# A change to a kernel

A Trainium2 kernel in raw Bass. Each change is traced through the code before it is run; then its result is given, and at the end why.

## The inputs

From the reference program:

~~~python
D_MODEL = 1024
BATCH = 1
SEQ = 1024
DEPTH = 2
GRID_W = 64
CTX_LEN = 256
RET_HEADS = 8
RET_DK = 64
RET_DV = 64
QK_WIDTH = RET_HEADS * RET_DK
RET_WIDTH = RET_HEADS * RET_DV
CONV_CH = 512
CONV_WIDTH = 31
MIX_WIDTH = RET_WIDTH + CONV_CH
D_FF = 4 * D_MODEL
CHUNK = 128
ROPE_BASE = 10000.0
LN_EPS = 1e-5
DEEPNORM_ALPHA = (2 * DEPTH) ** 0.25
DEEPNORM_BETA = (8 * DEPTH) ** -0.25
Q_OFF = 0
K_OFF = Q_OFF + QK_WIDTH
V_OFF = K_OFF + QK_WIDTH
G_OFF = V_OFF + RET_WIDTH
A_OFF = G_OFF + RET_WIDTH
B_OFF = A_OFF + CONV_CH
IN_WIDTH = B_OFF + CONV_CH
kernel_name = 'hybrid_retention_conformer_dit'
_drawn_inputs = setup_inputs
def setup_inputs(seed: int = 0) -> dict:
    key = jax.random.key(seed)
    ks = jax.random.split(key, 22)
    f32 = jnp.float32
    def nrm(k, shape, s):
        return jax.random.normal(k, shape, f32) * s
    base_rate = jnp.log(-jnp.log1p(-(2.0 ** (-5.0 - jnp.arange(RET_HEADS, dtype=f32)))))
    v_scale = jnp.ones((IN_WIDTH,), f32).at[V_OFF:G_OFF].set(DEEPNORM_BETA)
    return {
        'x': nrm(ks[0], (BATCH, SEQ, D_MODEL), 1.0),
        'c': nrm(ks[1], (BATCH, D_MODEL), 1.0),
        'ctx': nrm(ks[2], (BATCH, CTX_LEN, D_MODEL), 1.0),
        'c_ctx': nrm(ks[3], (D_MODEL,), 1.0),
        'w_ada': nrm(ks[4], (DEPTH, D_MODEL, 6 * D_MODEL), 0.5 * D_MODEL ** -0.5),
        'b_ada': nrm(ks[5], (DEPTH, 6 * D_MODEL), 0.01),
        'w_in': nrm(ks[6], (DEPTH, D_MODEL, IN_WIDTH), D_MODEL ** -0.5) * v_scale,
        'ret_log_rate_fwd': base_rate + nrm(ks[7], (DEPTH, RET_HEADS), 0.1),
        'ret_log_rate_bwd': base_rate + nrm(ks[8], (DEPTH, RET_HEADS), 0.1),
        'ret_gn_w': 1.0 + nrm(ks[9], (DEPTH, RET_WIDTH), 0.02),
        'ret_gn_b': nrm(ks[10], (DEPTH, RET_WIDTH), 0.02),
        'conv_w': nrm(ks[11], (DEPTH, CONV_WIDTH, CONV_CH), CONV_WIDTH ** -0.5),
        'conv_b': nrm(ks[12], (DEPTH, CONV_CH), 0.02),
        'conv_ln_w': 1.0 + nrm(ks[13], (DEPTH, CONV_CH), 0.02),
        'conv_ln_b': nrm(ks[14], (DEPTH, CONV_CH), 0.02),
        'w_out': nrm(ks[15], (DEPTH, MIX_WIDTH, D_MODEL), DEEPNORM_BETA * MIX_WIDTH ** -0.5),
        'ln1_w': 1.0 + nrm(ks[16], (DEPTH, D_MODEL), 0.02),
        'ln1_b': nrm(ks[17], (DEPTH, D_MODEL), 0.02),
        'w_ff1': nrm(ks[18], (DEPTH, D_MODEL, D_FF), D_MODEL ** -0.5),
        'w_ff2': nrm(ks[19], (DEPTH, D_FF, D_MODEL), DEEPNORM_BETA * D_FF ** -0.5),
        'ln2_w': 1.0 + nrm(ks[20], (DEPTH, D_MODEL), 0.02),
        'ln2_b': nrm(ks[21], (DEPTH, D_MODEL), 0.02),
    }
def setup_inputs(seed=0):
    import zlib
    import numpy as np
    out = dict(_drawn_inputs(seed))
    spreads = {}
    factors = {'b_ada': 6.312,
     'ret_log_rate_fwd': 22.648,
     'ret_log_rate_bwd': 22.712,
     'ret_gn_w': 41.925,
     'ret_gn_b': 41.938,
     'conv_b': 8.0,
     'conv_ln_w': 34.129,
     'conv_ln_b': 34.402}
    for name, (base, spread) in spreads.items():
        noise = np.random.default_rng([zlib.crc32(name.encode()), seed]).standard_normal(out[name].shape)
        drawn = base * np.exp(spread * noise) if base else spread * noise
        out[name] = jnp.asarray(drawn.astype(out[name].dtype))
    for name, factor in factors.items():
        out[name] = (out[name] * factor).astype(out[name].dtype)
    return out
~~~

## The kernel

This version passes the check below. Parts that the changes do not touch are left out, as marked.

~~~python
from contextlib import ExitStack
import numpy as np
import concourse.bass as bass
from concourse import mybir
from concourse.alu_op_type import AluOpType as ALU
F32 = mybir.dt.float32
F32R = mybir.dt.float32r
ACT = mybir.ActivationFunctionType
AX = mybir.AxisListType
P = 128
D = 1024
KT = D // P
DEPTH = 2
CTX_TILES, LAT_TILES = 2, 8
NT = CTX_TILES + LAT_TILES
NTOK = NT * P
HEADS, DK = 8, 64
PAIRS = HEADS // 2
CONV = 512
TAPS = 31
REACH = TAPS // 2
FF = 4 * D
IN_WIDTH = 6 * 512
GRID_W = 64
EPS = 1e-5
ALPHA = float((2 * DEPTH) ** 0.25)
K_SCALE = DK ** -0.5
UNIT = 1024
BLK = 256
NBLK = FF // BLK
RING = 6
IN_UNITS, OUT_UNITS = 24, 8
LAYER_UNITS = IN_UNITS + OUT_UNITS + 4 * NBLK
UT = REACH + CTX_TILES * P + 2 * REACH + LAT_TILES * P + REACH
def tiles_of(layer):
    return list(range(0 if layer < DEPTH - 1 else CTX_TILES, NT))
def chunks_of(layer):
    lat = [(CTX_TILES, 4), (CTX_TILES + 4, 4)]
    return ([(0, CTX_TILES)] if layer < DEPTH - 1 else []) + lat
GROUPS = [("AB", 0), ("AB", 1), ("Q", 0), ("AB", 2), ("Q", 1), ("AB", 3), ("Q", 2), ("Q", 3)]
UNIT_OF = {group: sum(2 if kind == "AB" else 4 for kind, _ in GROUPS[:i]) for i, group in enumerate(GROUPS)}
PROJ_BANKS = 3
ADA_BUFS = 4
ADA_FIRST, ADA_TAIL = 12, 6
ADA_LATE = 2
def conv_chain(layer):
    lat = len(chunks_of(layer)) - 2
    return [(tap, lat + r) for tap in range(TAPS) for r in range(2)] + [(tap, r) for r in range(lat) for tap in range(TAPS)]
def mix_in_plan(layer):
    tiles = tiles_of(layer)
    runs = len(chunks_of(layer))
    steps = []
    for kind, i in GROUPS:
        if kind == "AB":
            steps += [(half, i, r) for r in range(runs) for half in "BA"]
        else:
            steps += [(kind, i, t) for t in range(NT)]
    def last_step(u):
        group = max((g for g in GROUPS if UNIT_OF[g] <= u), key=UNIT_OF.get)
        kind = group[0] if group[0] == "Q" else "BA"[u - UNIT_OF[group]]
        return max(n for n, st in enumerate(steps) if st[:2] == (kind, group[1]))
    loads = [(u, 0 if u < RING else last_step(u - RING)) for u in range(4, IN_UNITS + 4)]
    chain = conv_chain(layer)
    group_end = {last_step(UNIT_OF[g] + (1 if g[0] == "AB" else 3)) for g in GROUPS}
    plan, evacs, posts, ready = [], list(range(len(steps))), [i for i, st in enumerate(steps) if st[0] == "Q"], []
    scored, valued, scanned, evac_at, taps = set(), set(), set(), {}, []
    n = 0
    ada = [(g, half) for g in range(ADA_FIRST + ADA_TAIL * layer, ADA_FIRST + ADA_TAIL * (layer + 1) - ADA_LATE) for half in range(2)]
    rows = []
    while n < len(steps) or posts or len(valued) < PAIRS * len(tiles) or ada or rows:
        if n < len(steps):
            plan.append(("proj", n))
            for k in range(2 if n in group_end else 1):
                if loads and loads[0][1] <= n:
                    plan.append(("load", loads.pop(0)[0]))
            if steps[n][:2] == GROUPS[-1] and steps[n][2] in (5, 9):
                plan += [("ada_load", g, 4 if steps[n][2] == 5 else 8) for g, half in ada[:2 * ADA_BUFS] if half and g % ADA_BUFS // 2 == (steps[n][2] == 9)]
            if n == len(steps) - 1:
# ... lines 79 to 107 left out
            if kind == "Q" and p and t in tiles and (p - 1, t) not in valued:
# ... lines 109 to 160 left out
    hidden, shares = 2 * runs * NBLK, 2 * n * NBLK
# ... lines 162 to 188 left out
def build(nc, x, c, ctx, c_ctx, w_ada, b_ada, w_in, rate_f, rate_b, gn_w, gn_b, conv_w, conv_b,
          cln_w, cln_b, w_out, ln1_w, ln1_b, w_ff1, w_ff2, ln2_w, ln2_b, const_cols, const_rope, out):
    es = ExitStack()
    with es:
        es.enter_context(nc.allow_non_contiguous_dma(reason="small per-channel columns"))
        def sb(name, shape, dt=F32):
            return es.enter_context(nc.sbuf_tensor(name, shape, dt))
        def sem(name):
            return es.enter_context(nc.semaphore(name))
        ada_d = nc.dram_tensor("ada_rows", (DEPTH, 2, 6 * D), F32, kind="Internal").ap()
        o_d = nc.dram_tensor("retention_rows", (DEPTH, NTOK, 512), F32, kind="Internal").ap()
        g_d = nc.dram_tensor("gate_rows", (DEPTH, NTOK, 512), F32, kind="Internal").ap()
        cv_d = nc.dram_tensor("conv_columns", (DEPTH, 4, P, NTOK), F32, kind="Internal").ap()
        x_d = nc.dram_tensor("residual_rows", (LAT_TILES * P, D), F32, kind="Internal").ap()
        with nc.sbuf_tensor("plain_words", [P, 2, KT, NTOK], F32) as plain:
# ... lines 204 to 211 left out
        KEEP, Y_SIZE = 656, 6400
        WORK = KEEP + NT * D + Y_SIZE
# ... lines 214 to 216 left out
            def take(*shape):
                n = int(np.prod(shape))
                piece = work[:, state[0]:state[0] + n]
                state[0] += n
                assert state[0] <= limit, (state[0], limit)
                if len(shape) == 2:
                    piece = piece.rearrange("p (a b) -> p a b", b=shape[1])
                elif len(shape) == 3:
                    piece = piece.rearrange("p (a b c) -> p a b c", b=shape[1], c=shape[2])
                return piece
# ... lines 227 to 246 left out
        XA = KEEP
        YA = XA + NT * D
        X = work[:, XA:YA].rearrange("p (t d) -> p t d", d=D)
# ... lines 250 to 290 left out
        banks = [es.enter_context(nc.psum_tensor(f"bank{i}", [P, 512], F32)) for i in range(8)]
# ... lines 292 to 305 left out
        S = {name: sem(name) for name in counts}
        S.update({name: [sem(f"{name}{i}") for i in range(2)] for name in pairs})
        def counted_before(l):
            base = {name: 0 for name in S}
            for before in range(l):
                for part in layer_counts(before):
                    for name, count in part.items():
                        base[name] += count
            return base
        BEFORE = [counted_before(l) for l in range(DEPTH)]
        PLANS = [mix_in_plan(l) for l in range(DEPTH)]
        def group_of_unit(u):
            return max((g for g in GROUPS if UNIT_OF[g] <= u), key=UNIT_OF.get)
        def unit_parts(l, u):
            if u < IN_UNITS:
                kind, i = group = group_of_unit(u)
                if kind == "AB":
                    at = (5, 4)[u - UNIT_OF[group]] * 512 + i * P
                    return [(slice(0, UNIT), w_in[l, :, at:at + P].rearrange("(k p) n -> p k n", p=P))]
                parts = []
                for kk in range(2):
                    k = 2 * (u - UNIT_OF[group]) + kk
                    w = w_in[l, k * P:(k + 1) * P, :]
                    src = w[:, 0:4 * 512].rearrange("p (s c) -> p s c", s=4)[:, :, i * P:(i + 1) * P]
                    parts.append((slice(kk * 512, kk * 512 + 512), src))
                return parts
            u -= IN_UNITS
            if u < OUT_UNITS:
                k = 2 * (u % 4)
                src = w_out[l, k * P:(k + 2) * P, (u // 4) * 512:(u // 4 + 1) * 512]
                return [(slice(0, UNIT), src.rearrange("(k p) n -> p k n", p=P))]
            u -= OUT_UNITS
            return mlp_unit_parts(l, u // 4, u % 4)
        def mlp_unit_parts(l, b, s):
            if s < 2:
                src = w_ff1[l, :, bass.ds(b * BLK + s * P, P)].rearrange("(k p) n -> p k n", p=P)
            else:
                src = w_ff2[l, bass.ds(b * BLK + (s - 2) * P, P), :]
            return [(slice(0, UNIT), src)]
        def fetch(act, parity, parts):
            for cols, src in parts:
                dst = raw[:, parity, cols]
                if len(src.shape) == 3:
                    dst = dst.rearrange("p (a b) -> p a b", b=src.shape[2])
                act.dma_start(dst, src).then_inc(raw_in[parity], 32 // len(parts))
        def slot(s, part):
            if s < 4:
                return (w_hi, w_lo)[part][:, s, :]
            return (h_hi, h_lo)[part][:, :, :].rearrange("p a b -> p (a b)")[:, (s - 4) * UNIT:(s - 3) * UNIT]
        def mlp_slot(place):
            return (place + 2) % 4
        def slot_of(u):
            return u % RING if u < IN_UNITS + OUT_UNITS else mlp_slot(u - IN_UNITS - OUT_UNITS)
        def unit_released(eng, l, u):
            s0 = BEFORE[l]
            if u < IN_UNITS:
# ... lines 362 to 365 left out
                else:
                    last_use = ("Q" if kind == "Q" else "BA"[part], i)
                    eng.wait_ge(S["proj_done"], s0["proj_done"] + 1 + max(n for n, st in enumerate(PLANS[l][0]) if st[:2] == last_use))
            else:
                g, part = (u - IN_UNITS) // 4, u % 4
# ... lines 371 to 374 left out
        def slot_free(eng, l, u):
            n_in = IN_UNITS + OUT_UNITS
            if u < RING:
                if l:
                    eng.wait_ge(S["y_done"], BEFORE[l - 1]["y_done"] + 2 * len(tiles_of(l - 1)) * NBLK)
            elif u < n_in:
                unit_released(eng, l, u - RING)
            else:
                unit_released(eng, l, {0: n_in - 6, 1: n_in - 5, 2: n_in - 2, 3: n_in - 1}[u - n_in])
        def split_high(act, l, u, following):
            un = l * LAYER_UNITS + u
            act.wait_ge(raw_in[un % 2], 32 * (un // 2 + 1))
            slot_free(act, l, u)
            nc.scalar.activation(slot(slot_of(u), 0), raw[:, un % 2, :], ACT.Copy).then_inc(w_high, 1)
            if following is not None:
                if un:
                    act.wait_ge(w_ready, un)
                fetch(act, (un + 1) % 2, unit_parts(*following))
        def next_unit(l, u):
            if u + 1 < LAYER_UNITS:
                return (l, u + 1)
            return (l + 1, 0) if l + 1 < DEPTH else None
        def split_low(pool, l, u):
            un = l * LAYER_UNITS + u
            pool.wait_ge(w_high, un + 1)
            s = slot_of(u)
            nc.gpsimd.tensor_tensor(slot(s, 1), raw[:, un % 2, :], slot(s, 0).bitcast(F32), ALU.subtract).then_inc(w_ready, 1)
        def three_passes(out_ps, hi, lo, whi, wlo, first, last):
            nc.tensor.matmul(out_ps, hi, whi, start=first, stop=False)
            nc.tensor.matmul(out_ps, hi, wlo, start=False, stop=False)
            return nc.tensor.matmul(out_ps, lo, whi, start=False, stop=last)
# ... lines 406 to 418 left out
        def in_chunks(l, which):
            chunks = [(0, CTX_TILES)] + chunks_of(DEPTH - 1) if which == 0 else chunks_of(l)
            return [(t0, n, k) for t0, n in chunks for k in range(KT)]
        N_IN0 = len(in_chunks(0, 0))
        def share_bank(l, i):
            order = (6, 2, 3, 4, 5) if 2 * len(tiles_of(l)) % 5 == 0 else (2, 3, 4, 5)
            return banks[order[i % len(order)]]
        def share_banks(l):
            return 5 if 2 * len(tiles_of(l)) % 5 == 0 else 4
        def tr_bank(which, j):
            return banks[((6, 7), (6, 7, 4, 5))[which][j % (4 if which else 2)]]
        def by_vector(ln, j):
            return j % 2 == 1
        def beside_ln1(l):
            T, k, turns = tiles_of(l), 0, []
            items = in_chunks(l, 1)
            for turn in range(len(T) + 2):
                turns.append([])
                room = 8 if turn <= len(T) else KT * CTX_TILES * 2
                while k < len(items) - KT and T.index(items[k][0] + items[k][1] - 1) + 4 <= turn and sum(items[i][1] for i in turns[-1]) < room:
                    turns[-1].append(k)
                    k += 1
            assert k == len(items) - KT
            return turns
        def ada_bank(g):
            return banks[g % 2 + (6 if g < ADA_FIRST or g % ADA_TAIL >= ADA_TAIL - ADA_LATE else 0)][0:2, :].rearrange("p (a n) -> p a n", a=2)
        def ada_load(eng, g):
            l, j, buf = g // 12, g % 12, g % ADA_BUFS
            eng.dma_start(ada_w[buf], w_ada[l, :, j * 512:(j + 1) * 512].rearrange("(k p) n -> p k n", p=P)).then_inc(adaw_in[buf], 16)
        def ada_bias_load(eng, g):
            l, j, buf = g // 12, g % 12, g % ADA_BUFS
            eng.dma_start(ada_b[buf], b_ada[l, j * 512:(j + 1) * 512].partition_broadcast(2).rearrange("p (a n) -> p a n", a=2)).then_inc(adaw_in[buf], 16)
        def ada_products(pe, g, half):
            if half == 0:
                pe.wait_ge(adaw_in[g % ADA_BUFS], 32 * (g // ADA_BUFS + 1))
                if g >= 2:
                    pe.wait_ge(ada_row, g - 1)
            for k in range(4 * half, 4 * half + 4):
                mm = nc.tensor.matmul(ada_bank(g), cond_s[:, k, :], ada_w[g % ADA_BUFS][:, k, :].rearrange("p (a n) -> p a n", a=2),
                                      start=k == 0, stop=k == KT - 1)
            if half:
                mm.then_inc(ada_done, 1)
        def cond_of(t):
            return 1 if t < CTX_TILES else 0
        def ln_source_ready(eng, l, which, t_last):
            if which:
                eng.wait_ge(S["ln1_done"], BEFORE[l]["ln1_done"] + tiles_of(l).index(t_last) + 1)
            elif l:
                eng.wait_ge(S["ln2_done"], BEFORE[l - 1]["ln2_done"] + tiles_of(l - 1).index(t_last) + 1)
            else:
                eng.wait_ge(S["x_in"], BEFORE[0]["x_in"] + 32)
        def conv_ranges(l):
            lat = 2 * REACH + CTX_TILES * P
            runs = [(CTX_TILES * P, 512, lat), (CTX_TILES * P + 512, 512, lat + 512)]
            return ([(0, CTX_TILES * P, 0)] if l < DEPTH - 1 else []) + runs
        def has_query(l, t):
            return t in tiles_of(l)
        def queries_before(l, q):
            return sum(has_query(l, i % NT) for i in range(q))
        def row_of(l, p, t):
            T = tiles_of(l)
            return p * len(T) + T.index(t)
        block = es.enter_context(nc.Block())
        @block.sync
        def _(sp):
# ... lines 484 to 487 left out
            def ada_store(g):
                sp.wait_ge(ada_row, g + 1)
                l, j = g // 12, g % 12
                sp.dma_start(ada_d[l, :, j * 512:(j + 1) * 512].rearrange("c (a n) -> c a n", a=2), ada_o[g % 2]).then_inc(ada_st[g % 2], 16)
            def ada_stored(groups):
                for par in range(2):
                    sp.wait_ge(ada_st[par], 16 * (groups // 2))
            def modulation(l, which, done):
                for i, sec in enumerate((0, 1, 3, 4)[2 * which:2 * which + 2]):
                    for cd in range(2):
                        sp.dma_start(modc[:, 2 * which + i, cd, :], ada_d[l, cd, sec * D:(sec + 1) * D].rearrange("(k p) -> p k", p=P)).then_inc(done, 16)
            def small_loads(l):
                for d, rate in enumerate((rate_f, rate_b)):
                    sp.dma_start(decay[:, d, :], rate[l].partition_broadcast(P)).then_inc(S["small_in"], 16)
                modulation(l, 0, S["small_in"])
                sp.dma_start(cb, conv_b[l].rearrange("(k p) -> p k", p=P)).then_inc(S["conv_in"], 16)
                for ct in range(4):
                    sp.dma_start(cw[:, ct, :], conv_w[l, :, ct * P:(ct + 1) * P].rearrange("w p -> p w")).then_inc(S["conv_in"], 16)
# ... lines 506 to 518 left out
            for l in range(DEPTH):
# ... lines 520 to 523 left out
                else:
                    for i, (t0, nt) in enumerate(chunks_of(DEPTH - 1)):
                        ln_source_ready(sp, l, 0, t0 + nt - 1)
                        rows_at = slice((t0 - CTX_TILES) * P, (t0 - CTX_TILES + nt) * P)
                        sp.dma_start(x_d[rows_at, :].rearrange("(t p) d -> p t d", p=P), X[:, t0:t0 + nt, :]).then_inc(x_st, 16)
                sp.wait_ge(S["split_in"], s0["split_in"] + N_IN0)
                if l:
# ... lines 531 to 535 left out
                R = len(conv_ranges(l))
# ... lines 537 to 562 left out
                def residual(j):
                    t = T[j]
                    sp.wait_ge(S["mixtr_done"], s0["mixtr_done"] + j + 1)
                    if j >= 2:
                        sp.wait_ge(S["z_read"], s0["z_read"] + j - 1)
                    if l:
                        src = x_d[(t - CTX_TILES) * P:(t - CTX_TILES + 1) * P, :]
                    elif t < CTX_TILES:
                        src = ctx[0, t * P:(t + 1) * P, :]
                    else:
                        src = x[0, (t - CTX_TILES) * P:(t - CTX_TILES + 1) * P, :]
                    sp.dma_start(X[:, t, :], src).then_inc(S["res_in"][j % 2], 16)
# ... lines 575 to 601 left out
                for cd in range(2):
                    sp.dma_start(gate2[:, cd, :], ada_d[l, cd, 5 * D:6 * D].partition_broadcast(P)).then_inc(S["gate2_in"], 16)
                sp.wait_ge(S["h_split"], s0["h_split"] + 2 * len(chunks_of(l)) * NBLK)
                for i, r in enumerate((ln2_w, ln2_b)):
                    sp.dma_start(ln2_rows[:, i, :], r[l].partition_broadcast(P)).then_inc(S["gate2_in"], 16)
# ... lines 607 to 614 left out
        def _(pe):
# ... lines 616 to 619 left out
            def transpose_step(l, which, j):
                s0, base = BEFORE[l], N_IN0 * which
                t0, n, k = in_chunks(l, which)[j]
                if k == 0:
                    ln_source_ready(pe, l, which, t0 + n - 1)
                nb = 4 if which else 2
                if j >= nb:
                    pe.wait_ge(S["mod_in"], s0["mod_in"] + base + j - nb + 1)
                for i in range(n):
                    mm = nc.tensor.transpose(tr_bank(which, j)[:, i * P:(i + 1) * P], X[:, t0 + i, k * P:(k + 1) * P], ident)
                mm.then_inc(S["tr_in"], 1)
            pe.wait_ge(ada_row, ADA_FIRST)
            for l in range(DEPTH):
# ... lines 633 to 667 left out
                for a in plan:
# ... lines 669 to 682 left out
                    elif a[0] == "post":
# ... lines 684 to 689 left out
                        if has_query(l, steps[a[1]][2]):
                            for h in range(2):
                                nc.tensor.transpose(ps_tr[:, h * P:(h + 1) * P], src[:, h * P:(h + 1) * P], ident)
                        nc.tensor.matmul(ps_u[:, 0:2 * P], src[:, P:2 * P], v_dec, start=True, stop=True).then_inc(S["u_done"], 1)
                    elif a[0] == "scores":
                        _, p, t = a
                        r = row_of(l, p, t)
                        pe.wait_ge(S["qd_done"], s0["qd_done"] + r + 1)
                        if r:
                            pe.wait_ge(S["prob_done"], s0["prob_done"] + r)
                        nc.tensor.matmul(ps_sc[:, 0:2 * P], qk_t[:, t, 1, :], q_diag[:, r % 2, :], start=True, stop=True).then_inc(S["score_done"], 1)
                    elif a[0] == "values":
                        _, p, t = a
# ... lines 703 to 707 left out
                        for h in range(2):
                            nc.tensor.matmul(ps_o[:, h * DK:(h + 1) * DK], probs[:, r % 2, h * P:(h + 1) * P], v_sb[:, t, h * DK:(h + 1) * DK], start=True, stop=True)
                        nc.tensor.matmul(ps_o[:, P:3 * P], qk_t[:, t, 0, :], s_diag[:, r % 2, :], start=True, stop=True).then_inc(S["val_done"], 1)
                    elif a[0] == "ada":
                        _, g, half = a
# ... lines 713 to 717 left out
                for st in range(n + 3):
                    if st < n:
# ... lines 720 to 722 left out
                        elif st == 0:
# ... lines 724 to 726 left out
                            pe.wait_ge(S["comb_b"], s0["comb_b"] + n * PAIRS)
                            pe.wait_ge(S["conv_op"], s0["conv_op"] + 4 * TAPS * len(chunks))
                        for ct in range(4):
                            mm = nc.tensor.transpose(ps_c[st % 2][:, ct * P:(ct + 1) * P], cv_in[:, st % 2, ct, :], ident)
# ... lines 731 to 741 left out
                    if 0 <= j < n:
# ... lines 743 to 750 left out
                        mm.then_inc(S["mixtr_done"], 1)
                for j, steps_now in enumerate(beside_ln1(l)):
                    if j < n:
                        pe.wait_ge(S["z_read"], s0["z_read"] + n + j - 1)
                        project(pe, l, IN_UNITS + 4, T[j], ps_z[j % 2][:, :], j == 0, j == n - 1, S["z_done"])
                    for i in steps_now:
                        transpose_step(l, 1, i)
                chunks = chunks_of(l)
                HB, YB, NY = 2 * len(chunks), 2 * n, share_banks(l)
                u0 = l * LAYER_UNITS + IN_UNITS + OUT_UNITS
                def hidden(b, ci, first):
                    t0, nt = chunks[ci]
                    for f in range(2):
                        j = 2 * ci + f
                        if ci == 0:
                            pe.wait_ge(w_ready, b * 4 + (u0 + f + 1))
                        if j >= 2 or not first:
                            pe.wait_ge(S["relu_done"], s0["relu_done"] + b * HB + (j - 1))
                        cols = slice(t0 * P, (t0 + nt) * P)
                        for k in range(KT):
                            wc = slice(k * P, (k + 1) * P)
                            o = banks[j % 2][:, 0:nt * P]
                            if first and f == 0:
                                pe.wait_ge(S["split_in"], s0["split_in"] + N_IN0 + KT * ci + k + 1)
                            nc.tensor.matmul(o, slot(mlp_slot(f), 0)[:, wc], x_hi[:, k, cols], start=k == 0, stop=False)
                            nc.tensor.matmul(o, slot(mlp_slot(f), 0)[:, wc], x_lo[:, k, cols], start=False, stop=False)
                            mm = nc.tensor.matmul(o, slot(mlp_slot(f), 1)[:, wc], x_hi[:, k, cols], start=False, stop=k == KT - 1)
                        mm.then_inc(S["h_done"], 1)
                def share(b, first):
                    for ti, t in enumerate(T):
                        for half in range(2):
                            yi = 2 * ti + half
                            if yi == 0:
                                pe.wait_ge(w_ready, b * 4 + (u0 + 4))
                            for ci, (t0, _) in enumerate(chunks):
                                if t == t0 and half == 0:
                                    pe.wait_ge(S["h_split"], s0["h_split"] + b * HB + 2 * (ci + 1))
                            if yi >= NY or not first:
                                pe.wait_ge(S["y_read"], s0["y_read"] + b * YB + (yi - NY + 1))
                            for f in range(2):
                                wc = slice(half * 512, (half + 1) * 512)
                                cols = slice(t * P, (t + 1) * P)
                                mm = three_passes(share_bank(l, yi)[:, :], h_hi[:, f, cols], h_lo[:, f, cols],
                                                  slot(mlp_slot(2 + f), 0)[:, wc], slot(mlp_slot(2 + f), 1)[:, wc], f == 0, f == 1)
                            mm.then_inc(S["y_done"], 1)
                for ci in range(len(chunks)):
                    if ci == len(chunks) - 1:
                        for i in range(KT * ci, KT * (ci + 1)):
                            transpose_step(l, 1, i)
                    hidden(0, ci, True)
                share(0, True)
                with pe.Fori(1, NBLK) as b:
                    for ci in range(len(chunks)):
                        hidden(b, ci, False)
                    share(b, False)
        @block.scalar
        def _(act):
            act.wait_ge(cond_in, 32)
            nc.scalar.activation(cond_s, cond, ACT.Silu).then_inc(cond_ready, 1)
            fetch(act, 0, unit_parts(0, 0))
            def normalise(l, ln, j):
                t = tiles_of(l)[j]
                act.wait_ge(S[ln + "_shift"], BEFORE[l][ln + "_shift"] + j + 1)
                nc.scalar.activation(X[:, t, :], X[:, t, :], ACT.Identity, bias=shift[:, j % 2, :], scale=rs[:, j % 2, :]).then_inc(S[ln + "_act"], 1)
            def load(l, u):
                split_high(act, l, u, next_unit(l, u))
            def modulate_step(l, which, j):
                s0, base = BEFORE[l], N_IN0 * which
                t0, n, k = in_chunks(l, which)[j]
                act.wait_ge(S["tr_in"], s0["tr_in"] + base + j + 1)
                if j >= 2:
                    act.wait_ge(S["split_in"], s0["split_in"] + base + j - 1)
                cd = cond_of(t0)
                nc.scalar.activation(mod32[:, j % 2, 0:n * P], tr_bank(which, j)[:, 0:n * P], ACT.Identity,
                                     bias=modc[:, 2 * which, cd, k:k + 1], scale=modc[:, 2 * which + 1, cd, k:k + 1]).then_inc(S["mod_in"], 1)
            for l in range(DEPTH):
# ... lines 827 to 838 left out
                R = len(conv_ranges(l))
                act.wait_ge(S["zero_set"], s0["zero_set"] + 1)
                for a in plan:
                    if a[0] == "load":
                        load(l, a[1])
                    elif a[0] == "masks":
# ... lines 845 to 852 left out
                        for h in range(2):
                            rows64 = slice(h * DK, (h + 1) * DK)
                            last = nc.scalar.activation(c_dec[rows64, :, :], decay[rows64, :, h::2], ACT.Exp, scale=-float(P))
                        last.then_inc(S["dec_op"], 1)
                        act.wait_ge(S["mask_arg"], s0["mask_arg"] + 1)
                        nc.scalar.activation(masks, masks, ACT.Exp).then_inc(S["mask_exp"], 1)
# ... lines 859 to 897 left out
                    elif a[0] == "post":
# ... lines 899 to 906 left out
                        for h in range(2):
                            r64 = slice(h * DK, (h + 1) * DK)
                            last = nc.scalar.activation(kv_u[r64, t, :, :], ps_u[r64, h * P:(h + 1) * P].rearrange("p (a b) -> p a b", b=DK), ACT.Copy)
                        last.then_inc(S["u_evac"], 1)
                    elif a[0] == "scores":
                        _, p, t = a
# ... lines 913 to 916 left out
                        for h in range(2):
                            r64 = slice(h * DK, (h + 1) * DK)
                            last = nc.scalar.activation(q_diag[r64, r % 2, h * P:(h + 1) * P], qk_t[r64, t, 0, :], ACT.Copy)
                        last.then_inc(S["qd_done"], 1)
                    elif a[0] == "values":
                        _, p, t = a
# ... lines 923 to 926 left out
                        for h in range(2):
                            r64 = slice(h * DK, (h + 1) * DK)
                            last = nc.scalar.activation(s_diag[r64, r % 2, h * P:(h + 1) * P].rearrange("p (a b) -> p a b", b=DK), state[r64, t, :, :], ACT.Copy)
                        last.then_inc(S["sd_done"], 1)
                for st in range(n + 2):
                    if st < n:
# ... lines 933 to 942 left out
                    if 0 <= j < n:
                        act.wait_ge(S["mixtr_done"], s0["mixtr_done"] + j + 1)
                        for half in range(2):
                            dst = x_hi[:, 4 * half:4 * half + 4, T[j] * P:(T[j] + 1) * P]
                            last = nc.scalar.activation(dst, banks[half][:, :].rearrange("p (a b) -> p a b", b=P), ACT.Copy)
                        last.then_inc(S["mix_hi"], 1)
                    if st < n:
                        act.wait_ge(S["conv_aff"], s0["conv_aff"] + st + 1)
# ... lines 951 to 958 left out
                for turn, steps_now in enumerate(beside_ln1(l)):
                    if 1 <= turn <= n:
                        normalise(l, "ln", turn - 1)
                    for i in steps_now:
                        modulate_step(l, 1, i)
                chunks = chunks_of(l)
                HB, YB = 2 * len(chunks), 2 * n
                u0 = l * LAYER_UNITS + IN_UNITS + OUT_UNITS
                def hidden(b, j, first=False):
                    nt = chunks[j // 2][1]
                    act.wait_ge(S["h_done"], s0["h_done"] + b * HB + (j + 1))
                    if j >= 2 or not first:
                        act.wait_ge(S["h_sq"], s0["h_sq"] + b * HB + (j - 1))
                    nc.scalar.activation(relu[:, j % 2, 0:nt * P], banks[j % 2][:, 0:nt * P], ACT.Relu).then_inc(S["relu_done"], 1)
                def next_weights(b, next_fetches):
                    for sl, following in enumerate(next_fetches):
                        if sl == 2:
                            act.wait_ge(S["y_done"], s0["y_done"] + b * YB + YB)
                        un = u0 + 4 + sl
                        act.wait_ge(raw_in[un % 2], b * 64 + 32 * (un // 2 + 1))
                        nc.scalar.activation(slot(mlp_slot(sl), 0), raw[:, un % 2, :], ACT.Copy).then_inc(w_high, 1)
                        if following is not None:
                            act.wait_ge(w_ready, b * 4 + un)
                            fetch(act, (un + 1) % 2, following)
                def rest_of(b):
                    return [mlp_unit_parts(l, b, place) for place in (1, 2, 3)]
                for ci, (t0, nt) in enumerate(chunks):
                    if ci == 0:
                        load(l, IN_UNITS + OUT_UNITS + 2)
                    if ci == len(chunks) - 1:
                        for i in range(KT * ci, KT * (ci + 1)):
                            modulate_step(l, 1, i)
                        load(l, IN_UNITS + OUT_UNITS + 3)
                    hidden(0, 2 * ci, True)
                    hidden(0, 2 * ci + 1, True)
                    act.wait_ge(S["tr_in"], s0["tr_in"] + N_IN0 + KT * (ci + 1))
                    for t in range(t0, t0 + nt):
                        nc.scalar.activation(X[:, t, :], X[:, t, :], ACT.Copy, scale=ALPHA).then_inc(S["scaled"], 1)
                next_weights(0, [*rest_of(1), mlp_unit_parts(l, 2, 0)])
                with act.Fori(1, NBLK - 2) as b:
                    for j in range(HB):
                        hidden(b, j)
                    next_weights(b, [*rest_of(b + 1), mlp_unit_parts(l, b + 2, 0)])
                more = l + 1 < DEPTH
                for j in range(HB):
                    hidden(NBLK - 2, j)
                next_weights(NBLK - 2, [*rest_of(NBLK - 1), unit_parts(l + 1, 0) if more else None])
                for j in range(HB):
                    hidden(NBLK - 1, j)
                for j in range(n):
                    normalise(l, "ln2", j)
        @block.gpsimd
        def _(pool):
            nc.gpsimd.memset(neg_half, -0.5).then_inc(half_set, 1)
            pool.wait_ge(half_set, 1)
            for l in range(DEPTH):
                s0, T = BEFORE[l], tiles_of(l)
                n = len(T)
                for u in range(4):
                    split_low(pool, l, u)
                pool.wait_ge(S["split_in"], s0["split_in"] + N_IN0)
                if l:
                    pool.wait_ge(x_st, 32)
                nc.gpsimd.memset(diag_both, 0.0).then_inc(S["zero_set"], 1)
                steps, plan = PLANS[l]
                q = 0
                for a in plan:
                    if a[0] == "load":
                        split_low(pool, l, a[1])
# ... lines 1028 to 1102 left out
                def mlp_block(b, units):
                    for sl in range(units):
                        un = u0 + 4 + sl
                        pool.wait_ge(w_high, b * 4 + (un + 1))
                        nc.gpsimd.tensor_tensor(slot(mlp_slot(sl), 1), raw[:, un % 2, :], slot(mlp_slot(sl), 0).bitcast(F32), ALU.subtract).then_inc(w_ready, 1)
# ... lines 1108 to 1112 left out
        def _(dve):
            chained = [0]
            def link(ins):
                chained[0] += 1
                ins.then_inc(dve_chain, 1)
                dve.wait_ge(dve_chain, chained[0])
            def ada_bias(g):
                dve.wait_ge(ada_done, g + 1)
                if g >= 2:
                    dve.wait_ge(ada_st[g % 2], 16 * (g // 2))
                nc.vector.tensor_tensor(ada_o[g % 2], ada_bank(g), ada_b[g % ADA_BUFS], ALU.add).then_inc(ada_row, 1)
            for g in range(ADA_FIRST):
                ada_bias(g)
            def split_step(l, which, j):
                s0, base = BEFORE[l], N_IN0 * which
                t0, n, k = in_chunks(l, which)[j]
                cols = slice(t0 * P, (t0 + n) * P)
                m32 = mod32[:, j % 2, 0:n * P]
                dve.wait_ge(S["mod_in"], s0["mod_in"] + base + j + 1)
                nc.vector.tensor_copy(x_hi[:, k, cols], m32).then_inc(S["hi_in"], 1)
                dve.wait_ge(S["hi_in"], s0["hi_in"] + base + j + 1)
                nc.vector.tensor_tensor(x_lo[:, k, cols], m32, x_hi[:, k, cols].bitcast(F32), ALU.subtract).then_inc(S["split_in"], 1)
            def row_stats(par, t, done):
                for half in range(2):
                    nc.vector.bn_stats(bn[:, par, 6 * half:6 * half + 6], X[:, t, half * 512:(half + 1) * 512]).then_inc(dve_chain, 1)
                chained[0] += 2
                dve.wait_ge(dve_chain, chained[0])
                link(nc.vector.bn_aggr(mv[:, par, :], bn[:, par, :]))
                nc.vector.tensor_scalar(mv[:, par, 1:2], mv[:, par, 1:2], EPS, None, ALU.add).then_inc(done, 1)
            def ln_shift(l, j, ln):
                dve.wait_ge(S[ln + "_pow"], BEFORE[l][ln + "_pow"] + j + 1)
                nc.vector.scalar_tensor_tensor(shift[:, j % 2, :], mv[:, j % 2, 0:1], -1.0, rs[:, j % 2, :], ALU.mult, ALU.mult).then_inc(S[ln + "_shift"], 1)
            def ln_weight(l, j, ln, ln_rows):
                if by_vector(ln, j):
                    dve.wait_ge(S[ln + "_act"], BEFORE[l][ln + "_act"] + j + 1)
                    xt = X[:, tiles_of(l)[j], :]
                    nc.vector.tensor_tensor(xt, xt, ln_rows[:, 0, :], ALU.mult).then_inc(S[ln + "_x"], 1)
            for l in range(DEPTH):
# ... lines 1151 to 1165 left out
                R = len(runs)
                F_ORDER = list(range(NT))
                B_ORDER = [1, 0] + list(range(NT - 1, CTX_TILES - 1, -1))
                for a in plan:
                    if a[0] == "evac" and steps[a[1]][0] == "A":
# ... lines 1171 to 1177 left out
                        at = REACH + t0 * P + (2 * REACH if t0 >= CTX_TILES else 0)
                        nc.vector.tensor_tensor(u_t[:, ct % 2, at:at + nt * P], ps_proj[i % PROJ_BANKS][:, 0:nt * P], sig[:, 0:nt * P], ALU.mult).then_inc(S["glu_done"], 1)
                    elif a[0] == "ada_row":
                        ada_bias(a[1])
                    elif a[0] == "masks":
# ... lines 1183 to 1186 left out
                        for h in range(HEADS):
                            link(nc.vector.tensor_scalar(masks[:, h, :], dist[:, 1, :], decay[:, 1, h:h + 1], None, ALU.mult))
                            last = nc.vector.scalar_tensor_tensor(masks[:, h, :], dist[:, 0, :], decay[:, 0, h:h + 1], masks[:, h, :], ALU.mult, ALU.add)
                            if h < HEADS - 1:
                                link(last)
                        last.then_inc(S["mask_arg"], 1)
                        dve.wait_ge(S["mask_exp"], s0["mask_exp"] + 1)
                        link(nc.vector.scalar_tensor_tensor(masks, masks, K_SCALE, ident_s.unsqueeze(1).to_broadcast([P, HEADS, P]), ALU.mult, ALU.add))
# ... lines 1195 to 1254 left out
                for st in range(n + 3):
# ... lines 1256 to 1291 left out
                    if 0 <= j < n:
                        dve.wait_ge(S["mix_hi"], s0["mix_hi"] + j + 1)
                        cols = slice(T[j] * P, (T[j] + 1) * P)
                        for half in range(2):
                            last = nc.vector.tensor_tensor(x_lo[:, 4 * half:4 * half + 4, cols], banks[half][:, :].rearrange("p (a b) -> p a b", b=P),
                                                           x_hi[:, 4 * half:4 * half + 4, cols].bitcast(F32), ALU.subtract)
                        last.then_inc(S["mix_lo"], 1)
                dve.wait_ge(S["gate_in"], s0["gate_in"] + 64)
                dve.wait_ge(S["mod2_in"], s0["mod2_in"] + 64)
                nc.vector.tensor_scalar(modc[:, 3, :, :], modc[:, 3, :, :], 1.0, None, ALU.add).then_inc(S["one_added"], 1)
                for st, steps_now in enumerate(beside_ln1(l)):
                    if st < n:
                        dve.wait_ge(S["z_done"], s0["z_done"] + n + st + 1)
# ... lines 1305 to 1312 left out
                    for i in steps_now:
                        split_step(l, 1, i)
                chunks = chunks_of(l)
                HB, YB = 2 * len(chunks), 2 * n
                def hidden(b, j, first):
                    t0, nt = chunks[j // 2]
                    cols = slice(t0 * P, (t0 + nt) * P)
                    w = nt * P
                    a32 = act32[:, j % 2, 0:w]
                    dve.wait_ge(S["relu_done"], s0["relu_done"] + b * HB + (j + 1))
                    if j >= 2 or not first:
                        dve.wait_ge(S["h_split"], s0["h_split"] + b * HB + (j - 1))
                    rl = relu[:, j % 2, 0:w]
                    nc.vector.tensor_tensor(a32, rl, rl, ALU.mult).then_inc(S["h_sq"], 1)
                    dve.wait_ge(S["h_sq"], s0["h_sq"] + b * HB + (j + 1))
                    if j == 0 and not first:
                        dve.wait_ge(S["y_done"], s0["y_done"] + b * YB)
                    nc.vector.tensor_copy(h_hi[:, j % 2, cols], a32).then_inc(S["h_high"], 1)
                    dve.wait_ge(S["h_high"], s0["h_high"] + b * HB + (j + 1))
                    nc.vector.tensor_tensor(h_lo[:, j % 2, cols], a32, h_hi[:, j % 2, cols].bitcast(F32), ALU.subtract).then_inc(S["h_split"], 1)
                def share(b, first, last=False):
                    for ti, t in enumerate(T):
                        if first:
                            if ti == 0:
                                dve.wait_ge(S["gate2_in"], s0["gate2_in"] + 32)
                            dve.wait_ge(S["scaled"], s0["scaled"] + ti + 1)
                        for half in range(2):
                            yi = 2 * ti + half
                            hc = slice(half * 512, (half + 1) * 512)
                            dve.wait_ge(S["y_done"], s0["y_done"] + b * YB + (yi + 1))
                            if yi >= 2 or not first:
                                dve.wait_ge(S["y_add"], s0["y_add"] + b * YB + (yi - 1))
                            nc.vector.tensor_tensor(y_t[:, yi % 2, :], share_bank(l, yi)[:, :], gate2[:, cond_of(t), hc], ALU.mult).then_inc(S["y_read"], 1)
                            dve.wait_ge(S["y_read"], s0["y_read"] + b * YB + (yi + 1))
                            nc.vector.tensor_tensor(X[:, t, hc], X[:, t, hc], y_t[:, yi % 2, :], ALU.add).then_inc(S["y_add"], 1)
                        if last:
                            dve.wait_ge(S["y_add"], s0["y_add"] + b * YB + 2 * (ti + 1))
                            row_stats(ti % 2, t, S["ln2_var"])
                            if ti >= 1:
                                ln_shift(l, ti - 1, "ln2")
                            if ti == 2:
                                dve.wait_ge(S["gate2_in"], s0["gate2_in"] + 64)
                            if ti >= 2:
                                ln_weight(l, ti - 2, "ln2", ln2_rows)
                for ci in range(len(chunks)):
                    if ci == len(chunks) - 1:
                        for i in range(KT * ci, KT * (ci + 1)):
                            split_step(l, 1, i)
                    hidden(0, 2 * ci, True)
                    hidden(0, 2 * ci + 1, True)
                share(0, True)
                with dve.Fori(1, NBLK - 1) as b:
                    for j in range(HB):
                        hidden(b, j, False)
                    share(b, False)
                for j in range(HB):
                    hidden(NBLK - 1, j, False)
                share(NBLK - 1, False, last=True)
                ln_shift(l, n - 1, "ln2")
                ln_weight(l, n - 2, "ln2", ln2_rows)
                ln_weight(l, n - 1, "ln2", ln2_rows)
INPUTS = ["x", "c", "ctx", "c_ctx", "w_ada", "b_ada", "w_in", "ret_log_rate_fwd", "ret_log_rate_bwd",
          "ret_gn_w", "ret_gn_b", "conv_w", "conv_b", "conv_ln_w", "conv_ln_b", "w_out", "ln1_w", "ln1_b",
          "w_ff1", "w_ff2", "ln2_w", "ln2_b"]
def kernel(**inputs):
    import concourse.bacc as bacc
    from concourse.bass_utils import run_bass_kernel_spmd
    nc = bacc.Bacc("TRN2", target_bir_lowering=False, num_devices=1)
    arrays = {name: np.ascontiguousarray(inputs[name]) for name in INPUTS}
    arrays.update(shape_constants())
    args = [nc.dram_tensor(f"in_{name}", a.shape, mybir.dt.from_np(a.dtype), kind="ExternalInput").ap() for name, a in arrays.items()]
    out = nc.dram_tensor("out", (1, LAT_TILES * P, D), F32, kind="ExternalOutput").ap()
    build(nc, *args, out)
    result = run_bass_kernel_spmd(nc, [{f"in_{name}": a for name, a in arrays.items()}], core_ids=[0])
    return result.results[0]["out"]
~~~

## The check

Each version is built for the chip and then run in the instruction-level simulator with its race detector on. The run must end, and the outputs must be finite and agree with the reference within bounds. A version can fail by a data race, a semaphore race, a deadlock, NaN or inf, wrong values, a read of memory that it has not written, or a refusal by the build. The simulator fills memory that was never written with NaN and refuses most reads of bytes that still belong to an earlier tile. The race detector takes semaphore waits and drains, with what follows from them, as order. Queue order serves between TensorE's matmuls and transposes, except in the row-tile case below; on another engine it does not order a compute instruction's write after an earlier compute instruction's read, whatever the distance. It also counts as data races, when nothing orders them, two engines on one PSUM bank and 32-partition quadrant, reads included; two matmuls from different row tiles of one tiling mode into one bank and quadrant; and two Pool instructions in which different Q7 cores both read or both write the same 16 partitions, the cores being counted from each operand's start partition. A wait on an engine's compute instruction covers its earlier compute instructions. Most reads of SBUF or PSUM bytes last written under another tensor's name are refused, padding included.

## Change 1, to the kernel above

~~~diff
--- before.py
+++ after.py
@@ -776,8 +776,8 @@
                             nc.tensor.matmul(o, slot(mlp_slot(f), 0)[:, wc], x_lo[:, k, cols], start=False, stop=False)
                             mm = nc.tensor.matmul(o, slot(mlp_slot(f), 1)[:, wc], x_hi[:, k, cols], start=False, stop=k == KT - 1)
                         mm.then_inc(S["h_done"], 1)
-                def share(b, first):
-                    for ti, t in enumerate(T):
+                def share(b, first, tiles):
+                    for ti, t in tiles:
                         for half in range(2):
                             yi = 2 * ti + half
                             if yi == 0:
@@ -798,11 +798,15 @@
                         for i in range(KT * ci, KT * (ci + 1)):
                             transpose_step(l, 1, i)
                     hidden(0, ci, True)
-                share(0, True)
-                with pe.Fori(1, NBLK) as b:
+                every = list(enumerate(T))
+                share(0, True, every)
+                with pe.Fori(1, NBLK - 1) as b:
                     for ci in range(len(chunks)):
                         hidden(b, ci, False)
-                    share(b, False)
+                    share(b, False, every)
+                for ci, (t0, nt) in enumerate(chunks):
+                    hidden(NBLK - 1, ci, False)
+                    share(NBLK - 1, False, [(ti, t) for ti, t in every if t0 <= t < t0 + nt])
         @block.scalar
         def _(act):
             act.wait_ge(cond_in, 32)
@@ -1003,10 +1007,14 @@
                 for j in range(HB):
                     hidden(NBLK - 2, j)
                 next_weights(NBLK - 2, [*rest_of(NBLK - 1), unit_parts(l + 1, 0) if more else None])
-                for j in range(HB):
-                    hidden(NBLK - 1, j)
-                for j in range(n):
-                    normalise(l, "ln2", j)
+                for ci in range(len(chunks) + 1):
+                    if ci < len(chunks):
+                        for f in range(2):
+                            hidden(NBLK - 1, 2 * ci + f)
+                    if ci:
+                        t0, nt = chunks[ci - 1]
+                        for t in range(t0, t0 + nt):
+                            normalise(l, "ln2", T.index(t))
         @block.gpsimd
         def _(pool):
             nc.gpsimd.memset(neg_half, -0.5).then_inc(half_set, 1)
@@ -1330,8 +1338,8 @@
                     nc.vector.tensor_copy(h_hi[:, j % 2, cols], a32).then_inc(S["h_high"], 1)
                     dve.wait_ge(S["h_high"], s0["h_high"] + b * HB + (j + 1))
                     nc.vector.tensor_tensor(h_lo[:, j % 2, cols], a32, h_hi[:, j % 2, cols].bitcast(F32), ALU.subtract).then_inc(S["h_split"], 1)
-                def share(b, first, last=False):
-                    for ti, t in enumerate(T):
+                def share(b, first, tiles, last=False):
+                    for ti, t in tiles:
                         if first:
                             if ti == 0:
                                 dve.wait_ge(S["gate2_in"], s0["gate2_in"] + 32)
@@ -1360,14 +1368,16 @@
                             split_step(l, 1, i)
                     hidden(0, 2 * ci, True)
                     hidden(0, 2 * ci + 1, True)
-                share(0, True)
+                every = list(enumerate(T))
+                share(0, True, every)
                 with dve.Fori(1, NBLK - 1) as b:
                     for j in range(HB):
                         hidden(b, j, False)
-                    share(b, False)
-                for j in range(HB):
-                    hidden(NBLK - 1, j, False)
-                share(NBLK - 1, False, last=True)
+                    share(b, False, every)
+                for ci, (t0, nt) in enumerate(chunks):
+                    for f in range(2):
+                        hidden(NBLK - 1, 2 * ci + f, False)
+                    share(NBLK - 1, False, [(ti, t) for ti, t in every if t0 <= t < t0 + nt], last=True)
                 ln_shift(l, n - 1, "ln2")
                 ln_weight(l, n - 2, "ln2", ln2_rows)
                 ln_weight(l, n - 1, "ln2", ln2_rows)
~~~

### Trace

1. The diff, hunk by hunk.
 - PE `share` takes a list `tiles`; banks 6,2,3,4,5 and `y_read`, `y_done`, `h_split`, `w_ready` keep their formulas.
 - The PE loop stops at block NBLK-2. Block NBLK-1 becomes hidden(c0), share(c0), hidden(c1), share(c1), and so on, touching banks 0/1, the share banks, h_hi and h_lo.
 - ACT's last block runs the relus of chunk ci, then `normalise` of chunk ci-1 (`relu_done`, `ln2_shift`, `ln2_act`, X).
 - DVE `share` takes `tiles`.
 - DVE's last block alternates the two hidden steps of a chunk with that chunk's share, with `last=True` (`h_sq`, `h_high`, `h_split`, `y_read`, `y_add`, `ln2_var`, `ln2_shift`, `gate2_in`).

2. Loop ranges and counts. NBLK = 4096/256 = 16. PE now does block 0, Fori 1..14, and block 15 unrolled. DVE does block 0, Fori 1..14, and block 15. Layer 0 has chunks (0,2), (2,4), (6,4), so n = 10, HB = 6, YB = 20, NY = 5 (20 % 5 == 0). Layer 1 has chunks (2,4), (6,4), so n = 8, HB = 4, YB = 16, NY = 4. The filter `t0 <= t < t0 + nt` gives ti 0-1, 2-5, 6-9 in layer 0 and 0-3, 4-7 in layer 1. Every tile appears once and in order, so increments per semaphore are unchanged.

3. Is `h_split` still enough for each PE share in block 15? At `t == t0 and half == 0` PE waits for base + 90 + 2*(ci+1), which is +92, +94, +96 in layer 0. DVE's hidden steps for chunk ci precede its share for chunk ci, so +92 is posted before DVE waits on the first `y_done`. The DVE writes of chunk 1 go to columns 256-767, while share c0 reads columns 0-255. The old contents of all columns are released by `if j == 0 and not first`, which waits `y_done` >= base + 300, all of block 14. No overlap is left.

4. Do banks 0/1 collide? PE hidden j waits `relu_done` >= base + 90 + (j-1). For j = 2 that is 91, relu 0 finished; for j = 4 it is 93, relu 2 finished. Relu j waits `h_sq` >= 90 + (j-1), so relu[:, j%2] has been squared. The share banks are 2-6. These accesses are ordered by printed waits.

5. Does PE run into DVE's order through `y_read`? Share c1's last yi is 11 and waits `y_read` >= 300 + 7. DVE posts that at ti = 3, half 0. Hidden c2 (j = 4, 5) then needs `relu_done` 93 and 94, which come from relu 2 and 3, issued by ACT before its `normalise` of chunk 0. This chain by itself does not block.

6. Does ACT's late normalise block DVE's `ln_weight`? In layer 0 at ti = 3, `ln_weight(1)` waits `ln2_act` +2. ACT runs normalise(0) and (1) after relu 2 and 3. Shift 0 comes at ti = 1 and shift 1 at ti = 2. At ti = 5, `ln_weight(3)` waits +4; ACT reaches normalise(3) after relu 4 and 5, which need `h_sq` 93 and 94, posted by DVE's hidden c1, and PE's hidden c2, which by step 5 is free to run. Shift 3 comes at ti = 4. Read alone, this waiting is satisfiable. The Pool part (`layer_norm_part`) is left out, so its waits between `ln2_var` and `ln2_pow` are not judged.

7. Which other wait sits inside the last share? DVE has:
 `if ti == 2:` / `dve.wait_ge(S["gate2_in"], s0["gate2_in"] + 64)`.
 The sync engine's lines for `gate2_in` are two loads of `gate2` (+16 each, total 32), then
 `sp.wait_ge(S["h_split"], s0["h_split"] + 2 * len(chunks_of(l)) * NBLK)`,
 then two loads of `ln2_rows` (+16 each, total 64). The first 32 agree with DVE's own `+ 32` wait at ti = 0.

8. Numbers for layer 0. The sync engine needs `h_split` = base + 2*3*16 = base + 96. In the old order DVE ran all six hidden steps of block 15 before any share, so 96 was posted before ti = 2. In the new order:
 - before block 15: 90;
 - after hidden c0: 92; share c0 covers ti = 0, 1, neither of which reaches the wait;
 - after hidden c1: 94; share c1 begins at ti = 2.
 At ti = 2 DVE does both halves, `row_stats`, `ln_shift(1)`, then waits for `gate2_in` +64. The missing two `h_split` increments come only from DVE's own hidden steps j = 4 and j = 5, placed after share c1 in the same stream.

9. Can anything else raise either count? `h_split` is incremented only in DVE's `hidden`, on the `h_lo` subtraction; each printed call is counted: 6 in block 0, 6 in each of 14 loop trips, and 4 so far. `gate2_in` is at +32 from the gate loads; the other 32 sit behind the sync engine's wait. Sync line 607 onward comes after those loads in issue order and cannot supply them. So DVE waits on sync, sync waits on DVE. Both waits are unconditional.

10. Is the block met only in layer 0? Layer 1 has the same shape: the sync engine needs 2*2*16 = 64, and at ti = 2 DVE has posted 60 + 2 = 62. It would also stop, but layer 0 stops first. PE meanwhile can issue share c1 and hidden c2, then waits for `h_split` +96 at share c2; ACT halts on a later `ln2_shift`.

11. Build side. No new buffer, operand or engine use appears. `every` and `T` are defined on PE and DVE; `T` on ACT sits in left-out lines at the layer head, but `rest_of`, `chunks` and `n` are used from that scope, and PE, Pool and DVE have `T[j]`; ACT itself uses `T[j] * P` in the `mix_hi` copy, so the name exists there.

12. Weighing. The bank, column and `ln2_act` orders in steps 3 to 6 hold. No race was found ahead of the stop, and `ln2_rows` is never written in block 15, so its bytes cannot conflict. The cycle in step 8 is certain on every schedule: DVE at ti = 2 of block 15 needs the rows whose load waits for chunk 2's split. The forecast is a deadlock in layer 0.

Verdict before the run: it deadlocks (chance of passing: 2 in 100).

### Result

The version deadlocked.

~~~text
DeadlockException: Deadlock detected!
simulate(): machine quiescent with 8 timeline(s) still parked — deadlock:
  Core 0: DVE waits for PL, PL waits for SP, SP waits for DVE.
  The program has branches, so an instruction said to be still to come may never run.
  Core 0: DVE is stuck at I-15617 (TensorScalarPtr, kernel.py:1152): ln2_pow (Sem150) is 0 and must be >= 1. PL I-12199 (TensorTensor, kernel.py:1095) would add 1, but comes 1 instruction after I-12198, where PL is stuck; 17 more instructions would add to it.
  Core 0: PL is stuck at I-12198 (EventSemaphore, just before kernel.py:1095): gate2_in (Sem165) is 32 and must be >= 64. SP I-411 (DMACopy, kernel.py:606) would add 16, but SP is stuck at it; 5 more instructions would add to it.
  Core 0: SP is stuck at I-411 (DMACopy, kernel.py:606): h_split (Sem200) is 92 and must be >= 96. DVE I-15624 (TensorTensor, kernel.py:1340) would add 1, but comes 4 instructions after I-15617, where DVE is stuck; 15 more instructions would add to it.
  Core 0: PE is stuck at I-4819 (EventSemaphore, just before kernel.py:403): h_split (Sem200) is 92 and must be >= 94. DVE I-15624 (TensorTensor, kernel.py:1340) would add 1, but comes 4 instructions after I-15617, where DVE is stuck; 15 more instructions would add to it.
  Core 0: ACT is stuck at I-9994 (Activation, kernel.py:818): ln2_shift (Sem151) is 0 and must be >= 1. DVE I-15617 (TensorScalarPtr, kernel.py:1152) would add 1, but DVE is stuck at it; 17 more instructions would add to it.
~~~

## Trying a fix

Steps 7 to 9 found the circle: SP holds at `h_split` 92 of 96. Pool's `gate2_in` wait (32 of 64) stops DVE sooner, at `ln2_pow` 0 of 1, inside share c0. All norm steps must follow the last hidden step; ACT's `normalise` must follow every relu.

~~~diff
--- before.py
+++ after.py
@@ -1008,12 +1008,8 @@
                     hidden(NBLK - 2, j)
                 next_weights(NBLK - 2, [*rest_of(NBLK - 1), unit_parts(l + 1, 0) if more else None])
-                for ci in range(len(chunks) + 1):
-                    if ci < len(chunks):
-                        for f in range(2):
-                            hidden(NBLK - 1, 2 * ci + f)
-                    if ci:
-                        t0, nt = chunks[ci - 1]
-                        for t in range(t0, t0 + nt):
-                            normalise(l, "ln2", T.index(t))
+                for j in range(HB):
+                    hidden(NBLK - 1, j)
+                for j in range(n):
+                    normalise(l, "ln2", j)
         @block.gpsimd
         def _(pool):
@@ -1339,4 +1335,13 @@
                     dve.wait_ge(S["h_high"], s0["h_high"] + b * HB + (j + 1))
                     nc.vector.tensor_tensor(h_lo[:, j % 2, cols], a32, h_hi[:, j % 2, cols].bitcast(F32), ALU.subtract).then_inc(S["h_split"], 1)
+                def norm_step(ti, t):
+                    dve.wait_ge(S["y_add"], s0["y_add"] + (NBLK - 1) * YB + 2 * (ti + 1))
+                    row_stats(ti % 2, t, S["ln2_var"])
+                    if ti >= 1:
+                        ln_shift(l, ti - 1, "ln2")
+                    if ti == 2:
+                        dve.wait_ge(S["gate2_in"], s0["gate2_in"] + 64)
+                    if ti >= 2:
+                        ln_weight(l, ti - 2, "ln2", ln2_rows)
                 def share(b, first, tiles, last=False):
                     for ti, t in tiles:
@@ -1355,12 +1360,5 @@
                             nc.vector.tensor_tensor(X[:, t, hc], X[:, t, hc], y_t[:, yi % 2, :], ALU.add).then_inc(S["y_add"], 1)
                         if last:
-                            dve.wait_ge(S["y_add"], s0["y_add"] + b * YB + 2 * (ti + 1))
-                            row_stats(ti % 2, t, S["ln2_var"])
-                            if ti >= 1:
-                                ln_shift(l, ti - 1, "ln2")
-                            if ti == 2:
-                                dve.wait_ge(S["gate2_in"], s0["gate2_in"] + 64)
-                            if ti >= 2:
-                                ln_weight(l, ti - 2, "ln2", ln2_rows)
+                            norm_step(ti, t)
                 for ci in range(len(chunks)):
                     if ci == len(chunks) - 1:
@@ -1378,5 +1376,10 @@
                     for f in range(2):
                         hidden(NBLK - 1, 2 * ci + f, False)
-                    share(NBLK - 1, False, [(ti, t) for ti, t in every if t0 <= t < t0 + nt], last=True)
+                    final = ci == len(chunks) - 1
+                    if final:
+                        for ti, t in every:
+                            if t < t0:
+                                norm_step(ti, t)
+                    share(NBLK - 1, False, [(ti, t) for ti, t in every if t0 <= t < t0 + nt], last=final)
                 ln_shift(l, n - 1, "ln2")
                 ln_weight(l, n - 2, "ln2", ln2_rows)
~~~

DVE posts `h_split` 96 before its first norm step, so the sync engine can load `ln2_rows` and Pool can pass `gate2_in` 64. ACT finishes all relus without needing `ln2_shift`. Chunked shares remain, and each tile is normalised once in order. The new risk is the run of norm steps without shares between them: `mv` and `shift` then lean on the `dve_chain` waits and on left-out Pool waits. That seems small against the closed circle. Chance of passing: 88 in 100.

The patched version passed the check.

The run confirms that the new order breaks the circle in both layers; the patched version was not run on a chip. The patch cures the fault and keeps the chunked shares. It gives up the early `normalise` and the norm steps beside later hidden steps. "All norm steps must follow" is too strong: `norm_step` at ti = 0 only runs `row_stats`. The Pool waits in the forecast's risk were guessed at left-out lines.

## Why change 1 failed

The code's own waits decide the case: the `ln2_rows` load is held for the whole layer's `h_split` total, so nothing that needs `gate2_in` + 64, directly or through Pool, may stand before the last hidden step in DVE's stream. Before the change, DVE ran every hidden step of block 15 ahead of its share. A chip would hang as well: the Trainium skill's page on debugging hangs lists unsatisfiable semaphore waits as a usual cause.

The trace in hindsight. The forecast of a deadlock was right. Steps 7 to 9 decided it, with the right sync wait and target 96. Step 8's "after hidden c1: 94; share c1 begins at ti = 2" is never reached: DVE stops at ti = 1, in share c0. Step 12's "DVE at ti = 2 of block 15" has the same error. So has step 9's "4 so far": the count is 2 at the stop, four increments are missing rather than step 8's two, and the cycle runs through Pool, not directly between DVE and sync. Step 10's "PE meanwhile can issue share c1 and hidden c2" is false: PE stops at the start of share c1. Its "ACT halts on a later `ln2_shift`" is also wrong: ACT halts at the first. Step 10 also places the layer 1 stop at ti = 2; by the same path through Pool, DVE would stop at ti = 1 there too, with the count of 62 that the step gives. Step 6 left Pool's waits unjudged, since `layer_norm_part` is not printed; the result settles that Pool waits for `gate2_in` 64 before its first power. The failing version never reached layer 1; the patched version ran through both layers.

To carry over. When a block's phases are interleaved chunk by chunk, check each wait on another engine for a total that spans several chunks, here a DMA held for all `h_split` increments. Its target must be reachable before the first consumer of what it releases, through intermediate engines too.
